# A change to a kernel

A Trainium2 kernel in raw Bass for eight cores. Each change is traced through the code before it is run; then its result is given, and at the end why.

## The inputs

From the reference program:

~~~python
D_MODEL = 1024
BATCH = 4
SEQ = 4096
DEPTH = 1
LRU_WIDTH = D_MODEL // 2
LRU_BLOCKS = 8
LRU_BLOCK_DIM = LRU_WIDTH // LRU_BLOCKS
CONV_WIDTH = 4
RG_C = 8.0
LRU_MIN_RAD = 0.9
LRU_MAX_RAD = 0.999
RET_HEADS = 8
RET_HEAD_DIM = 64
RET_WIDTH = RET_HEADS * RET_HEAD_DIM
CHUNK = 128
ROPE_BASE = 10000.0
D_FF = 4 * D_MODEL
EPS = 1e-6
IN_SPLITS = (LRU_WIDTH, LRU_WIDTH, RET_WIDTH, RET_WIDTH, RET_WIDTH, RET_WIDTH, D_MODEL, D_MODEL)
D_IN = sum(IN_SPLITS)
def setup_inputs(seed: int = 0) -> dict:
    key = jax.random.key(seed)
    ks = jax.random.split(key, 20)
    L = DEPTH
    def nrm(k, shape, fan_in):
        return jax.random.normal(k, shape, jnp.float32) * fan_in ** -0.5
    u = jax.random.uniform(ks[9], (L, LRU_WIDTH), jnp.float32)
    rad2 = u * (LRU_MAX_RAD ** 2 - LRU_MIN_RAD ** 2) + LRU_MIN_RAD ** 2
    a_real = 0.5 * jnp.log(rad2)
    lru_lambda = -jnp.log(jnp.expm1(-a_real))
    return {
        "x": jax.random.normal(ks[0], (BATCH, SEQ, D_MODEL), jnp.float32),
        "norm1_g": 1.0 + 0.05 * jax.random.normal(ks[1], (L, D_MODEL), jnp.float32),
        "w_in": nrm(ks[2], (L, D_MODEL, D_IN), D_MODEL),
        "conv_w": nrm(ks[3], (L, CONV_WIDTH, LRU_WIDTH), CONV_WIDTH),
        "conv_b": 0.02 * jax.random.normal(ks[4], (L, LRU_WIDTH), jnp.float32),
        "lru_wr": nrm(ks[5], (L, LRU_BLOCKS, LRU_BLOCK_DIM, LRU_BLOCK_DIM), LRU_BLOCK_DIM),
        "lru_br": 0.02 * jax.random.normal(ks[6], (L, LRU_BLOCKS, LRU_BLOCK_DIM), jnp.float32),
        "lru_wi": nrm(ks[7], (L, LRU_BLOCKS, LRU_BLOCK_DIM, LRU_BLOCK_DIM), LRU_BLOCK_DIM),
        "lru_bi": 0.02 * jax.random.normal(ks[8], (L, LRU_BLOCKS, LRU_BLOCK_DIM), jnp.float32),
        "lru_lambda": lru_lambda,
        "w_branch_a": nrm(ks[10], (L, LRU_WIDTH, D_MODEL), LRU_WIDTH),
        "w_branch_b": nrm(ks[11], (L, RET_WIDTH, D_MODEL), RET_WIDTH),
        "w_out": nrm(ks[12], (L, D_MODEL, D_MODEL), D_MODEL),
        "norm2_g": 1.0 + 0.05 * jax.random.normal(ks[13], (L, D_MODEL), jnp.float32),
        "w_ff1": nrm(ks[14], (L, D_MODEL, D_FF), D_MODEL),
        "w_ff2": nrm(ks[15], (L, D_FF, D_MODEL), D_FF),
        "norm_f_g": 1.0 + 0.05 * jax.random.normal(ks[16], (D_MODEL,), jnp.float32),
    }
~~~

## The kernel

This version passes the check below. Parts that the changes do not touch are left out, as marked.

~~~python
import contextlib
import math
import numpy as np
import concourse.bass as bass
import concourse.mybir as mybir
from concourse.bass_utils import run_bass_kernel_spmd
F32 = mybir.dt.float32
BF16 = mybir.dt.bfloat16
AF = mybir.ActivationFunctionType
ALU = mybir.AluOpType
AX = mybir.AxisListType
D = 1024
# ... lines 13 to 15 left out
T = 512
NST = TOK // T
NALL = 2 * NST
LAST = NALL - 1
# ... lines 20 to 25 left out
        self.sems = sems
        self.seen = {}
    def wait_ge(self, name, val):
        if self.seen.get(name, 0) < val:
            self.seen[name] = val
            self.e.wait_ge(self.sems[name], val)
def pe_walk(do):
    def stats(nm, st, *chunks):
        for c in chunks:
            do(nm, st, c)
# ... lines 36 to 56 stand in the diff
        do("k", st, 3)
        do("gate", st, 3)
# ... lines 59 to 71 stand in the diff
    do("gate", st, 1)
# ... lines 73 to 80 stand in the diff
    do("v", st, 3)
    do("tq", st, 0)
    do("ga", st, 0)
    do("ga", st, 1)
    do("sc", st, 0)
    do("ga", st, 2)
    do("ga", st, 3)
    do("tq", st, 1)
    for t in range(4):
# ... lines 90 to 117 stand in the diff
                do("n2", st, j - 1)
        if nx:
            do("xa", nx, 0)
# ... lines 121 to 153 left out
def build_nc():
    nc = bass.Bass("TRN2", target_bir_lowering=False)
    def din(name, shape, dt=F32):
        return nc.dram_tensor(name, list(shape), dt, kind="ExternalInput").ap()
# ... lines 158 to 164 left out
    def sb(name, shape, dt=F32):
# ... lines 166 to 168 left out
    def heads(ap):
        return ap.rearrange("p (h d) -> p h d", h=8)
# ... lines 171 to 184 left out
    v_t = [sb(f"v_t{t}", [128, T], BF16) for t in range(4)]
    kdm = [sb(f"kdm{i}", [128, T], BF16) for i in range(2)]
    sgr = [sb(f"sgr{t}", [128, T]) for t in range(4)]
    rt = [[sb(f"rt{i}", [128, T]) for i in range(2)], [sgr[2], sgr[3]]]
    xa_ext = [sb(f"xa_ext{j}", [128, T + 3]) for j in range(4)]
    rl = [sb(f"rl{i}", [128, T]) for i in range(2)]
    gg = [sb(f"gg{i}", [128, T]) for i in range(2)] + [sgr[0], sgr[1]]
    L4b = [sb(f"L4_{i}", [128, T]) for i in range(2)]
    R = sb("R", [128, 3840])
    Rb = R.bitcast(BF16)
    def deep(i):
        return hidf[:, i * T:(i + 1) * T]
# ... lines 197 to 207 left out
    kvt = R[:, 0:T].rearrange("p (j n) -> p j n", j=4)
    tmp2 = R[:, T:2 * T]
    sqr = R[:, 2 * T:3 * T]
# ... lines 211 to 213 left out
    scT = [Rb[:, (10 + 2 * i) * T:(12 + 2 * i) * T].rearrange("p (a j n) -> p a j n", a=2, j=4) for i in range(2)]
# ... lines 215 to 222 stand in the diff
    stbf = [sb(f"stbf{i}", [128, 4, 128], BF16) for i in range(2)]
# ... lines 224 to 244 left out
    PB = [nc.alloc_psum_tensor(f"psP{i}", [128, 512], F32).ap() for i in range(2)]
    FB = [nc.alloc_psum_tensor(f"psF{i}", [128, 512], F32).ap() for i in range(2)]
# ... lines 247 to 254 left out
    for kind, st, i in walk:
        if kind in ("n1", "n2", "nf"):
# ... lines 257 to 259 left out
    for st in range(NALL):
        if st <= NST:
            h_no["n1", st] = len(h_no)
        if st >= NST:
            if st < LAST:
# ... lines 265 to 267 left out
    for st in range(NALL):
# ... lines 269 to 275 stand in the diff
            rope_no[nm, st, t] = len(rope_no)
    def ropes_upto(st):
        return 4 * st + 4 if st < NST else 4 * NST + 8 * (st - NST) + 8
# ... lines 279 to 285 stand in the diff
        held[bank] = u
# ... lines 287 to 294 stand in the diff
        elif kind in ("gate", "sc"):
            fill("X", (kind, st, i))
            fill("Y", (kind, st, i))
        elif kind in ("pa", "pb"):
# ... lines 299 to 304 stand in the diff
        n, c = 4 * st + i, 4 * m + i
        if nm in ("q", "k"):
            return "d_rope", rope_no[u] + 1
        if nm == "v":
            return "a_v", n + 1
        if nm == "gr":
            return "d_gr", c + 1
        if nm == "xa":
# ... lines 313 to 318 stand in the diff
            return "d_kv", st + 1
# ... lines 320 to 323 left out
        if nm == "gate":
# ... lines 325 to 331 left out
        if nm in ("pa", "pb", "wo", "f2"):
# ... lines 333 to 338 left out
        return (tile, BLK[kind] + (i // 4 if kind in ("sa", "sb", "pa", "pb", "wo", "f1", "f2") else 0))
    def finished(kind, st, i):
        m = st - NST
        if kind in ("sa", "sb", "pa", "pb", "wo"):
# ... lines 343 to 350 left out
    for pos, (kind, st, i) in enumerate(walk):
        if kind in BLK:
# ... lines 353 to 360 left out
    for key in w_order:
        if key not in w_place:
            s = min(range(4), key=lambda s: w_end[in_slot[s]][0])
            w_loads.append((key[1], s, in_slot[s], w_end[in_slot[s]][1]))
# ... lines 365 to 371 stand in the diff
        part = "a" if c < 4 else "b" if c < 8 else "c"
        if st > NST + 1:
            return "l_ya" if c < 4 else "l_yb", 16 * (st - NST - 1)
        return f"l_x{part}{st % 2}", 16 * (st // 2 + 1)
# ... lines 376 to 382 stand in the diff
             + ["l_xa0", "l_xa1", "l_xb0", "l_xb1", "l_xc0", "l_xc1", "l_ya", "l_yb", "l_ca", "l_cb", "l_cs", "s_oa", "s_ob"]
             + [f"l_w{i}" for i in range(4)] + [f"l_i{i}" for i in range(4)] + [f"l_c{b}" for b in range(30)])
    stack = contextlib.ExitStack()
    with stack:
        sems = {n: stack.enter_context(nc.semaphore(n)) for n in names}
        block = stack.enter_context(nc.Block())
        @block.sync
        def _(sync):
            q = Queue(sync, sems)
            def load_x(st):
                b = st % 2
                if st >= 2:
                    q.wait_ge("a_sq", stat_no["n1", st - 2, 7] + 1)
                    q.wait_ge("d_h", 8 * h_no["n1", st - 2] + 8)
                sync.dma_start(out=xbuf[b][:, 0:4 * T], in_=x_d[st][:, 0:4 * T]).then_inc(sems[f"l_xa{b}"], 16)
                sync.dma_start(out=xbuf[b][:, 4 * T:8 * T],
                               in_=x_d[st][:, 4 * T:8 * T]).then_inc(sems[f"l_xb{b}"], 16)
# ... lines 400 to 433 left out
        def _(pe):
# ... lines 435 to 439 left out
            def bank(b, u):
                if prior[b, u] is not None:
# ... lines 442 to 450 stand in the diff
                    q.wait_ge("d_one", 1)
# ... lines 452 to 455 left out
            def by_channel(nm, st, i):
# ... lines 457 to 462 left out
                ins.then_inc(sems["pe_" + nm], 1)
            def by_token(nm, st, t):
# ... lines 465 to 470 left out
                ins.then_inc(sems["pe_" + nm], 1)
            def gate(st, j):
# ... lines 473 to 481 left out
            def kv_prefix(st):
                q.wait_ge("p_kdc", 4 * st + 4)
                q.wait_ge("a_v", 4 * st + 4)
# ... lines 485 to 539 left out
            def branch(nm, st, j):
                wab = weights(nm, st, j).rearrange("p (s c n) -> p s c n", s=2, c=4)
                cols = slice((j % 4) * 128, (j % 4 + 1) * 128)
                if nm == "pa":
                    q.wait_ge("p_ya", 4 * (st - NST) + 4)
                else:
                    q.wait_ge("a_yb", 4 * (st - NST) + 4)
# ... lines 547 to 550 left out
                ins.then_inc(sems["pe_" + nm], 1)
            def w_out(st, j):
                w3 = v3(weights("wo", st, j), 8)
                out = two(("wo", st, j))
                for c in range(8):
                    q.wait_ge("p_m", 8 * (st - NST) + c + 1)
# ... lines 557 to 567 left out
            def ffn2(st, z):
                w3 = v3(weights("f2", st, z), 32)
# ... lines 570 to 576 stand in the diff
                if part == 3:
                    ins.then_inc(sems["pe_f2"], 1)
            def do(kind, st, i):
                if kind in ("n1", "n2", "nf"):
                    stat(kind, st, i)
                elif kind in ("xa", "ga", "sa", "sb"):
# ... lines 583 to 607 left out
        def _(a):
            q = Queue(a, sems)
            held_set = [""]
            def tables(*names):
                if held_set[0] not in names:
                    held_set[0] = names[0]
                    a.preload_act_table_set(names[0])
            EXP, SQRT, LN, GELU = ("exp_and_others", "sqrt_and_others", "natural_log_exp_and_others",
                                   "gelu_apprx_tanh_and_others")
            def square(nm, st, c):
                k = stat_no[nm, st, c]
                if nm == "n1":
                    q.wait_ge(*x_in(st, c))
                else:
                    q.wait_ge("d_wo" if nm == "n2" else "d_f2", 8 * (st - NST) + c + 1)
                if k >= 3:
                    q.wait_ge("pe_st", k - 2)
                a.activation(out=sqb[:, k % 3, :], in_=xT[st % 2][:, c, :], func=AF.Square).then_inc(sems["a_sq"], 1)
            def norm(nm, st):
# ... lines 627 to 638 left out
                a.activation(out=rstd[w], in_=SB_, func=AF.Ln, bias=epsc, scale=1.0).then_inc(sems["a_ln"], 1)
                q.wait_ge("a_ln", i + 1)
                a.activation(out=rstd[w], in_=rstd[w], func=AF.Exp, scale=-0.5).then_inc(sems["a_rs"], 1)
            def xa(st, j):
                n = 4 * st + j
                q.wait_ge("pe_xa", n + 1)
# ... lines 645 to 657 stand in the diff
                if n == 0:
# ... lines 659 to 668 left out
                a.activation(out=lru(L2d, L22, st, j), in_=GX, func=AF.Tanh, bias=hbr[:, j:j + 1],
                             scale=0.5).then_inc(sems["a_tr"], 1)
# ... lines 671 to 674 left out
                elif j >= 2:
                    q.wait_ge("p_ya", 4 * m + j - 1)
                else:
                    q.wait_ge("pe_o", 4 * m)
                a.activation(out=lru(L3d, L32, st, j), in_=GY, func=AF.Tanh, bias=hbi[:, j:j + 1],
                             scale=0.5).then_inc(sems["a_ti"], 1)
            def decays(st, j):
                n = 4 * st + j
                L2, L4 = lru(L2d, L22, st, j), lru(L4d, L4b, st, j)
                q.wait_ge("a_tr", n + 1)
                if st > NST:
                    q.wait_ge("d_sc", n - 1)
                elif st > 0:
                    q.wait_ge("d_sc", n - 3)
                tables(EXP, LN)
                a.activation(out=L4, in_=L2, func=AF.Exp, bias=n4sp[:, j:j + 1],
                             scale=n4sp[:, j:j + 1]).then_inc(sems["a_a"], 1)
                a.activation(out=L2, in_=L2, func=AF.Exp, bias=n8sp[:, j:j + 1],
                             scale=n8sp[:, j:j + 1]).then_inc(sems["a_a2"], 1)
            def factor(st, j):
                n = 4 * st + j
                L2 = lru(L2d, L22, st, j)
                q.wait_ge("a_a2", n + 1)
                tables(SQRT)
                a.activation(out=L2, in_=L2, func=AF.Sqrt, bias=sixt, scale=-1.0 / 16.0).then_inc(sems["a_mu"], 1)
            def gelu(st, j):
                m = st - NST
                q.wait_ge("pe_ga", 4 * m + j + 1)
                if m > 0:
                    q.wait_ge("p_ya", 4 * m)
# ... lines 705 to 711 stand in the diff
                q.wait_ge("pe_gr", 4 * m + t + 1)
                q.wait_ge("p_rope", ropes_upto(st))
                if m > 0:
                    q.wait_ge("p_yb", 4 * m)
# ... lines 716 to 722 stand in the diff
                q.wait_ge("pe_tq", c + 1)
                if c >= 1:
                    q.wait_ge("pe_sc", c)
                if st > NST:
                    q.wait_ge("p_ya", 4 * (st - NST) + 4)
                a.copy(out=qTs, in_=pT[:, 0:4, :]).then_inc(sems["a_qt"], 1)
                a.copy(out=kTs, in_=pT[:, 4:8, :]).then_inc(sems["a_kt"], 1)
            def ret_square(st, t):
                c = 4 * (st - NST) + t
# ... lines 732 to 738 stand in the diff
                    q.wait_ge("pe_o", c - 1)
                a.copy(out=stbf[c % 2], in_=st32).then_inc(sems["a_stb"], 1)
            def ret_norm(st, t):
                c = 4 * (st - NST) + t
                q.wait_ge("d_rd", c + 1)
                tables(LN)
                a.activation(out=ssq, in_=ssq, func=AF.Ln, bias=epsc, scale=1.0 / 64.0).then_inc(sems["a_l2"], 1)
                q.wait_ge("a_l2", c + 1)
                a.activation(out=ssq, in_=ssq, func=AF.Exp, bias=lnq, scale=-0.5).then_inc(sems["a_e2"], 1)
            def ret_out(st, t):
                q.wait_ge("pe_ty", 4 * (st - NST) + t + 1)
# ... lines 750 to 771 stand in the diff
                part = slice(half * 4 * T, (half + 1) * 4 * T)
                a.dma_start(out=out_d[m][:, part],
                            in_=xbuf[st % 2][:, part]).then_inc(sems["s_ob" if half else "s_oa"], 16)
# ... lines 775 to 793 stand in the diff
                value(st, 2)
# ... lines 795 to 819 stand in the diff
                qk(st, 0)
                for j in range(4):
                    gelu(st, j)
# ... lines 823 to 865 stand in the diff
                nx = st + 1 if st < LAST else None
                for c in range(8):
                    square("n2", st, c)
                if nx:
                    xa(nx, 0)
# ... lines 871 to 912 left out
            a.activation(out=nsp, in_=lam, func=AF.Exp, scale=-1.0).then_inc(sems["a_sp"], 1)
            q.wait_ge("a_sp", 1)
            q.wait_ge("d_one", 5)
            a.activation(out=nsp, in_=nsp, func=AF.Ln, bias=onec, scale=1.0).then_inc(sems["a_sp"], 1)
# ... lines 917 to 930 left out
        def _(v):
            q = Queue(v, sems)
            def apply_h(nm, st, c):
# ... lines 934 to 947 left out
            def apply_out(st, c):
                q.wait_ge("a_rs", norm_no["nf", st] + 1)
                x = xT[st % 2][:, c, :]
                v.scalar_tensor_tensor(out=x, in0=x, scalar=gf[:, c:c + 1], in1=rstd[0], op0=ALU.mult,
                                       op1=ALU.mult).then_inc(sems["d_xf"], 1)
            def conv(st, j):
                n, xc = 4 * st + j, lru(xc4, xc2, st, j)
                q.wait_ge("a_xa", n + 1)
# ... lines 956 to 964 left out
                v.tensor_scalar(out=xc, in0=xa_ext[j][:, 0:T], scalar1=convw[:, j, 0:1], scalar2=convb[:, j:j + 1],
                                op0=ALU.mult, op1=ALU.add).then_inc(sems["d_cv"], 1)
                for k in range(1, 4):
                    q.wait_ge("d_cv", 4 * n + k)
                    v.scalar_tensor_tensor(out=xc, in0=xa_ext[j][:, k:k + T], scalar=convw[:, j, k:k + 1], in1=xc,
                                           op0=ALU.mult, op1=ALU.add).then_inc(sems["d_cv"], 1)
            def gated(st, j):
                L3 = lru(L3d, L32, st, j)
                q.wait_ge("a_ti", 4 * st + j + 1)
                v.scalar_tensor_tensor(out=L3, in0=L3, scalar=1.0, in1=lru(xc4, xc2, st, j), op0=ALU.add,
                                       op1=ALU.mult).then_inc(sems["d_u"], 1)
            def scan(st, j):
                n, L3 = 4 * st + j, lru(L3d, L32, st, j)
                q.wait_ge("p_um", n + 1)
                q.wait_ge("a_a", n + 1)
                if st > 0:
                    q.wait_ge("p_hs", n - 3)
                if st == NST:
                    q.wait_ge("d_flag", 1)
                v.tensor_tensor_scan(out=L3, data0=lru(L4d, L4b, st, j), data1=L3, initial=hstate[:, j:j + 1],
                                     op0=ALU.mult, op1=ALU.add).then_inc(sems["d_sc"], 1)
            def rope(nm, st, t):
# ... lines 987 to 993 stand in the diff
                q.wait_ge("pe_" + nm, 4 * (st if nm == "k" else st - NST) + t + 1)
# ... lines 995 to 999 left out
                v.tensor_tensor(out=heads(r1), in0=P3, in1=cs, op=ALU.mult).then_inc(sems["d_r1"], 1)
                v.tensor_tensor(out=heads(r2)[:, :, 0:32], in0=P3[:, :, 32:64], in1=s_lo,
                                op=ALU.mult).then_inc(sems["d_r1"], 1)
                v.tensor_tensor(out=heads(r2)[:, :, 32:64], in0=P3[:, :, 0:32], in1=s_hi,
                                op=ALU.mult).then_inc(sems["d_rope"], 1)
            def state_add(i, u):
                q.wait_ge("pe_kv", i + 1)
# ... lines 1007 to 1013 stand in the diff
# ... lines 1014 to 1019 left out
                v.tensor_tensor(out=st32, in0=st32, in1=kvt, op=ALU.add).then_inc(sems["d_st"], 1)
# ... lines 1021 to 1027 stand in the diff
                q.wait_ge("l_cb", 16)
                q.wait_ge("a_kt", c + 1)
                if st > NST:
                    q.wait_ge("p_ya", 4 * (st - NST) + 4)
# ... lines 1032 to 1040 left out
            def ret_sum(st, t):
                q.wait_ge("a_s2", 4 * (st - NST) + t + 1)
                v.tensor_reduce(out=ssq, in_=heads(sqr), op=ALU.add, axis=AX.X).then_inc(sems["d_rd"], 1)
            def ret_scale(st, t):
                c = 4 * (st - NST) + t
# ... lines 1046 to 1057 stand in the diff
                                       op1=ALU.mult).then_inc(sems["d_" + nm], 1)
# ... lines 1059 to 1065 stand in the diff
                    state_add(st - 1, ("kvp", st - 1, 0))
                rope("k", st, 0)
                conv(st, 1)
# ... lines 1069 to 1107 stand in the diff
                decayed_scores(st, 0)
# ... lines 1109 to 1119 left out
            def merge(st):
# ... lines 1121 to 1134 stand in the diff
                        apply_h("n1", nx, j)
            def ffn(st):
                nx = st + 1 if st < LAST else None
                for c in range(8):
                    apply_h("n2", st, c)
# ... lines 1140 to 1220 left out
        def _(p):
            q = Queue(p, sems)
            def load_x(st):
                b = st % 2
                q.wait_ge("s_oa", 16 * (st - 2 - NST + 1))
                p.dma_start(out=xbuf[b][:, 0:4 * T], in_=x_d[st][:, 0:4 * T]).then_inc(sems["l_ya"], 16)
                q.wait_ge("s_ob", 16 * (st - 2 - NST + 1))
                q.wait_ge("d_rope", ropes_upto(st - 2))
                p.dma_start(out=xbuf[b][:, 4 * T:XW], in_=x_d[st][:, 4 * T:XW]).then_inc(sems["l_yb"], 16)
            def conv_bf16(st, j):
# ... lines 1231 to 1242 left out
            def gated_in(st, j):
                n, L3 = 4 * st + j, lru(L3d, L32, st, j)
                q.wait_ge("d_u", n + 1)
                q.wait_ge("a_mu", n + 1)
                p.tensor_tensor(out=L3, in0=L3, in1=lru(L2d, L22, st, j), op=ALU.mult).then_inc(sems["p_um"], 1)
            def carry(st, j):
                q.wait_ge("d_sc", 4 * st + j + 1)
                p.tensor_copy(out=hstate[:, j:j + 1],
                              in_=lru(L3d, L32, st, j)[:, T - 1:T]).then_inc(sems["p_hs"], 1)
            def lru_out(st, j):
# ... lines 1253 to 1257 left out
                p.tensor_tensor(out=yaT[:, j, :], in0=gg[j], in1=lru(L3d, L32, st, j),
                                op=ALU.mult).then_inc(sems["p_ya"], 1)
            def rope(nm, st, t):
                i = rope_no[nm, st, t]
                r1, r2 = rt[i % 2]
                q.wait_ge("d_rope", i + 1)
                if st == NST and nm == "q":
                    q.wait_ge("pe_kv", NST)
                if st > NST:
                    q.wait_ge("pe_tq", 4 * (st - NST))
                if st > 0 and nm == "k":
                    q.wait_ge("p_kdc", 4 * (st - 1) + t + 1)
                p.tensor_tensor(out=(q_r if nm == "q" else k_r)[t], in0=r1, in1=r2,
                                op=ALU.add).then_inc(sems["p_rope"], 1)
# ... lines 1272 to 1284 left out
            def state_decay(st, t):
                c = 4 * (st - NST) + t
                q.wait_ge("d_st", NST + c)
                q.wait_ge("a_stb", c + 1)
                p.tensor_tensor(out=st32, in0=st32, in1=cdec.unsqueeze(2).broadcast_to([128, 4, 128]),
                                op=ALU.mult).then_inc(sems["p_st"], 1)
            def ret_gate(st, t):
# ... lines 1292 to 1296 left out
                p.tensor_tensor(out=ybt, in0=tmp2, in1=sgr[t], op=ALU.mult).then_inc(sems["p_yb"], 1)
            def merge_sum(st, j):
# ... lines 1299 to 1305 stand in the diff
                if u == 0:
                    q.wait_ge("pe_wo", 8 * (st - NST) + 8)
                    q.wait_ge("p_m", 8 * (st - NST) + 8)
                    q.wait_ge("p_ya", 4)
                p.tensor_tensor(out=hid[:, u, :], in0=rl[u % 2], in1=rl[u % 2], op=ALU.mult).then_inc(sems["p_hid"], 1)
            def prefix(st):
                conv_bf16(st, 0)
                rope("k", st, 0)
# ... lines 1314 to 1316 left out
                cast(3)
                conv_bf16(st, 1)
# ... lines 1319 to 1350 stand in the diff
                    carry(st, j)
                    lru_out(st, j)
                for t in range(4):
                    state_decay(st, t)
                    ret_gate(st, t)
# ... lines 1356 to 1365 stand in the diff
                nx = st + 1 if st < LAST else None
                for u in range(32):
                    hidden(st, u)
                    if st == NST and u in (0, 4, 8, 11, 14, 18, 22, 26):
                        cast(1)
# ... lines 1371 to 1406 left out
            def cast(count):
                for _i in range(count):
                    b = casts.pop(0)
                    p.dma_start(out=scr[b], in_=wblk[b]).then_inc(sems[f"l_c{b}"], 16)
# ... lines 1411 to 1484 left out
    for core in range(8):
# ... lines 1486 to 1503 left out
    for core in range(8):
# ... lines 1505 to 1508 left out
~~~

## The check

Each version is built for the chip and then run in the instruction-level simulator with its race detector on. The run must end, and the outputs must be finite and agree with the reference within bounds. A version can fail by a data race, a semaphore race, a deadlock, NaN or inf, wrong values, a read of memory that it has not written, or a refusal by the build. The simulator fills memory that was never written with NaN and refuses most reads of bytes that still belong to an earlier tile.

## Change 1, to the kernel above

~~~diff
--- before.py
+++ after.py
@@ -36,21 +36,20 @@
     stats("n1", 0, *range(8))
     for st in range(NST):
         do("xa", st, 0)
+        do("xa", st, 1)
         if st > 0:
             do("kvp", st - 1, 0)
         do("k", st, 0)
-        do("xa", st, 1)
         do("v", st, 0)
-        stats("n1", st + 1, 0, 1)
         do("xa", st, 2)
-        stats("n1", st + 1, 2, 3)
+        do("xa", st, 3)
         do("k", st, 1)
-        stats("n1", st + 1, 4, 5)
-        do("xa", st, 3)
+        stats("n1", st + 1, 0, 1, 2)
+        do("v", st, 1)
+        stats("n1", st + 1, 3, 4, 5)
+        do("k", st, 2)
         stats("n1", st + 1, 6, 7)
-        do("v", st, 1)
         do("gate", st, 0)
-        do("k", st, 2)
         do("gate", st, 1)
         do("v", st, 2)
         do("gate", st, 2)
@@ -59,13 +58,13 @@
         do("v", st, 3)
     st = NST
     do("xa", st, 0)
+    do("xa", st, 1)
     do("kvp", st - 1, 0)
     do("k", st, 0)
-    do("xa", st, 1)
     do("xa", st, 2)
-    do("k", st, 1)
     do("xa", st, 3)
     do("q", st, 0)
+    do("k", st, 1)
     do("v", st, 0)
     do("gate", st, 0)
     do("q", st, 1)
@@ -73,8 +72,8 @@
     do("v", st, 1)
     do("gate", st, 2)
     do("k", st, 2)
+    do("gate", st, 3)
     do("q", st, 2)
-    do("gate", st, 3)
     do("v", st, 2)
     do("k", st, 3)
     do("q", st, 3)
@@ -90,28 +89,44 @@
         do("gr", st, t)
     do("sc", st, 1)
     do("okv", st, 0)
+    do("sa", st, 0)
     do("tq", st, 2)
+    do("sa", st, 1)
     do("ty", st, 0)
     do("sc", st, 2)
+    do("sa", st, 2)
     do("okv", st, 1)
+    do("sa", st, 3)
     do("tq", st, 3)
+    do("sa", st, 4)
     do("ty", st, 1)
     do("sc", st, 3)
+    do("sa", st, 5)
     do("okv", st, 2)
+    do("sa", st, 6)
     do("ty", st, 2)
+    do("sa", st, 7)
     do("okv", st, 3)
+    do("sb", st, 0)
+    do("sb", st, 1)
     do("ty", st, 3)
+    do("sb", st, 2)
     for st in range(NST, NALL):
         nx = st + 1 if st < LAST else None
+        if st > NST:
+            for j in range(8):
+                do("sa", st, j)
+                if j == 0:
+                    do("nf", st - 1, 7)
+            for j in range(3):
+                do("sb", st, j)
         for j in range(8):
-            do("sa", st, j)
-            if j == 0 and st > NST:
-                do("nf", st - 1, 7)
-            do("sb", st, j)
             do("pa", st, j)
             do("pb", st, j)
-            if nx and j >= 5:
-                stats("n1", nx, *((0, 1, 2, 3), (4, 5), (6, 7))[j - 5])
+            if j < 5:
+                do("sb", st, j + 3)
+            if nx and j >= 4:
+                stats("n1", nx, 2 * j - 8, 2 * j - 7)
         for j in range(8):
             do("wo", st, j)
             if j >= 1:
@@ -215,8 +230,8 @@
     ybt = Rb[:, 14 * T:15 * T]
     stage = R[:, 0:1664]
     mT = hid[:, 0:8, :]
-    siga = [deep(4 + i) for i in range(2)]
-    sigb = [deep(6 + i) for i in range(2)]
+    siga = [deep(i) for i in (14, 15, 4, 5, 6, 7, 12, 13)]
+    sigb = [deep(i) for i in (8, 9, 10, 11)]
     kdp = q_r
     ssq = sb("ssq", [128, 8])
     st32 = sb("st32", [128, 4, 128])
@@ -269,7 +284,7 @@
         if st < NST:
             order = [("k", t) for t in range(4)]
         elif st == NST:
-            order = [("k", 0), ("k", 1), ("q", 0), ("q", 1), ("k", 2), ("q", 2), ("k", 3), ("q", 3)]
+            order = [(nm, t) for t in range(4) for nm in ("k", "q")]
         else:
             order = [("q", t) for t in range(4)] + [("k", t) for t in range(4)]
         for nm, t in order:
@@ -279,7 +294,7 @@
     bank_no = {}
     prior = {}
     held = {}
-    turns = {"P": 0, "F": 0}
+    turns = {"P": 0, "F": 0, "all": 0}
     def fill(bank, u):
         bank_no[u] = bank
         prior[bank, u] = held.get(bank)
@@ -287,8 +302,12 @@
     for kind, st, i in walk:
         if kind in ("q", "k", "v", "gr", "xa", "ga", "kvp", "sa", "sb", "okv"):
             for nm in (("o", "kv") if kind == "okv" else (kind,)):
-                fill(("P", turns["P"] % 2), (nm, st, i))
-                turns["P"] += 1
+                if st < NST or st == NST and (kind != "sb" or i < 3):
+                    fill((("P", 0), ("F", 0), ("P", 1), ("F", 1))[turns["all"] % 4], (nm, st, i))
+                    turns["all"] += 1
+                else:
+                    fill(("P", turns["P"] % 2), (nm, st, i))
+                    turns["P"] += 1
         elif kind in ("wo", "f1") or kind == "f2" and i % 4 == 0:
             fill(("F", turns["F"] % 2), (kind, st, i if kind != "f2" else i // 4))
             turns["F"] += 1
@@ -299,6 +318,9 @@
             fill("X" if kind == "pa" else "Y", (kind, st, i))
         elif kind in ("tq", "ty"):
             fill("T", (kind, st, i))
+    def psum(u):
+        b = bank_no[u]
+        return (PB if b[0] == "P" else FB)[b[1]]
     def evicted(bank, u):
         nm, st, i = u
         m = st - NST
@@ -313,6 +335,8 @@
             return "a_xa", n + 1
         if nm == "ga":
             return "a_gg", c + 1
+        if m == 0 and (nm == "sa" or nm == "sb" and i < 3):
+            return "a_raw", i + 1 if nm == "sa" else 8 + i + 1
         if nm in ("sa", "sb"):
             return "a_" + nm, 8 * m + i + 1
         if nm == "kvp":
@@ -365,7 +389,7 @@
             w_uses[s] += 1
             w_place[key] = (s, "l_w%d" % s, 16 * w_uses[s])
             in_slot[s] = key
-    CAST_REST = [2, 1, 5, 10, 6, 8, 11, 7, 9] + list(range(12, 30))
+    CAST_REST = [2, 1, 5, 6, 7, 8, 10, 9, 11] + list(range(12, 30))
     def h1(st):
         return H[st % 2] if st < NST else H[0]
     def x_in(st, c):
@@ -376,7 +400,7 @@
     names = (["pe_st", "pe_q", "pe_k", "pe_v", "pe_xa", "pe_ga", "pe_gr", "pe_gtr", "pe_gti", "pe_tq", "pe_sc",
               "pe_o", "pe_kv", "pe_ty", "pe_sa", "pe_sb", "pe_pa", "pe_pb", "pe_wo", "pe_f1", "pe_f2"]
              + ["a_sq", "a_ln", "a_rs", "a_xa", "a_gg", "a_v", "a_gr", "a_tr", "a_ti", "a_a", "a_a2", "a_mu",
-                "a_qt", "a_kt", "a_s2", "a_l2", "a_e2", "a_stb", "a_yb", "a_sa", "a_sb", "a_rl", "a_sp"]
+                "a_qt", "a_kt", "a_s2", "a_l2", "a_e2", "a_stb", "a_yb", "a_sa", "a_sb", "a_raw", "a_rl", "a_sp"]
              + ["d_one", "d_zero", "d_par", "d_h", "d_xf", "d_cv", "d_u", "d_sc", "d_flag", "d_r1", "d_rope", "d_gr",
                 "d_qd", "d_sct", "d_kv", "d_st", "d_rd", "d_t2", "d_pa", "d_pb", "d_wo", "d_f2"]
              + ["p_cst", "p_h", "p_xcb", "p_um", "p_hs", "p_ya", "p_rope", "p_kdc", "p_st", "p_yb", "p_m", "p_hid"]
@@ -442,9 +466,8 @@
                     name, val = evicted(b, prior[b, u])
                     q.wait_ge(name, val)
             def two(u):
-                b = bank_no[u]
-                bank(b, u)
-                return (PB if b[0] == "P" else FB)[b[1]]
+                bank(bank_no[u], u)
+                return psum(u)
             def stat(nm, st, c):
                 i, k = norm_no[nm, st], stat_no[nm, st, c]
                 if k == 0:
@@ -570,7 +593,7 @@
                 j, part = z // 4, z % 4
                 if part == 0:
                     two(("f2", st, j))
-                out = FB[bank_no["f2", st, j][1]]
+                out = psum(("f2", st, j))
                 for f in range(8 * part, 8 * part + 8):
                     q.wait_ge("p_hid", 32 * (st - NST) + f + 1)
                     ins = pe.matmul(out, lhsT=w3[:, f, :], rhs=hid[:, f, :], start=(f == 0), stop=(f == 31))
@@ -645,13 +668,13 @@
                 if st > 0:
                     q.wait_ge("d_cv", 4 * (n - 4) + 4)
                     q.wait_ge("p_h", n - 3)
-                a.copy(out=xa_ext[j][:, 3:T + 3], in_=PB[bank_no["xa", st, j][1]]).then_inc(sems["a_xa"], 1)
+                a.copy(out=xa_ext[j][:, 3:T + 3], in_=psum(("xa", st, j))).then_inc(sems["a_xa"], 1)
             def value(st, t):
                 n = 4 * st + t
                 q.wait_ge("pe_v", n + 1)
                 if st > 0:
                     q.wait_ge("pe_kv", st if st <= NST else NST + 4 * (st - 1 - NST) + t + 1)
-                a.copy(out=v_t[t], in_=PB[bank_no["v", st, t][1]]).then_inc(sems["a_v"], 1)
+                a.copy(out=v_t[t], in_=psum(("v", st, t))).then_inc(sems["a_v"], 1)
             def gates(st, j):
                 n, m = 4 * st + j, st - NST
                 q.wait_ge("pe_gtr", n + 1)
@@ -705,7 +728,7 @@
                     if j >= 2:
                         q.wait_ge("p_yb", 4 * m)
                 tables(GELU)
-                a.activation(out=gg[j], in_=PB[bank_no["ga", st, j][1]],
+                a.activation(out=gg[j], in_=psum(("ga", st, j)),
                              func=AF.Gelu_apprx_tanh).then_inc(sems["a_gg"], 1)
             def gr_tanh(st, t):
                 m = st - NST
@@ -716,7 +739,7 @@
                 if t < 2:
                     q.wait_ge("p_ya", 4 * m + 2 + t + 1)
                 tables(EXP, GELU)
-                a.activation(out=sgr[t], in_=PB[bank_no["gr", st, t][1]], func=AF.Tanh,
+                a.activation(out=sgr[t], in_=psum(("gr", st, t)), func=AF.Tanh,
                              scale=0.5).then_inc(sems["a_gr"], 1)
             def qk(st, t):
                 c = 4 * (st - NST) + t
@@ -732,7 +755,7 @@
                 q.wait_ge("pe_o", c + 1)
                 if c >= 1:
                     q.wait_ge("d_rd", c)
-                a.activation(out=sqr, in_=PB[bank_no["o", st, t][1]], func=AF.Square).then_inc(sems["a_s2"], 1)
+                a.activation(out=sqr, in_=psum(("o", st, t)), func=AF.Square).then_inc(sems["a_s2"], 1)
             def state_bf16(c):
                 q.wait_ge("d_st", NST + c)
                 if c >= 2:
@@ -750,22 +773,31 @@
                 if st > NST:
                     q.wait_ge("pe_pb", 8 * (st - NST))
                 a.copy(out=ybT[:, :, t * 128:(t + 1) * 128], in_=pT[:, 0:4, :]).then_inc(sems["a_yb"], 1)
+            def gate_place(nm, st, j):
+                if st == NST and (nm == "sa" or j < 3):
+                    q.wait_ge("p_ya", 4)
+                if nm == "sb" and j >= 4:
+                    q.wait_ge("p_m", 8 * (st - NST) + j - 3)
+                return siga[j] if nm == "sa" else sigb[j % 4]
+            def raw_gate(nm, st, j):
+                q.wait_ge("pe_" + nm, j + 1)
+                a.copy(out=gate_place(nm, st, j), in_=psum((nm, st, j))).then_inc(sems["a_raw"], 1)
+            def tanh_in_place(nm, st, j):
+                q.wait_ge("a_raw", j + 1 if nm == "sa" else 8 + j + 1)
+                g = gate_place(nm, st, j)
+                tables(EXP, GELU)
+                a.activation(out=g, in_=g, func=AF.Tanh, scale=0.5).then_inc(sems["a_" + nm], 1)
             def merge_gate(nm, st, j):
-                n = 8 * (st - NST) + j
-                q.wait_ge("pe_" + nm, n + 1)
-                if j < 2:
-                    q.wait_ge("p_ya", 4 * (st - NST) + 4)
-                if n >= 2:
-                    q.wait_ge("p_m", n - 1)
+                q.wait_ge("pe_" + nm, 8 * (st - NST) + j + 1)
+                g = gate_place(nm, st, j)
                 tables(EXP, GELU)
-                a.activation(out=(siga if nm == "sa" else sigb)[j % 2], in_=PB[bank_no[nm, st, j][1]], func=AF.Tanh,
-                             scale=0.5).then_inc(sems["a_" + nm], 1)
+                a.activation(out=g, in_=psum((nm, st, j)), func=AF.Tanh, scale=0.5).then_inc(sems["a_" + nm], 1)
             def relu(st, u):
                 n = 32 * (st - NST) + u
                 q.wait_ge("pe_f1", n + 1)
                 if n >= 2:
                     q.wait_ge("p_hid", n - 1)
-                a.activation(out=rl[u % 2], in_=FB[bank_no["f1", st, u][1]], func=AF.Relu).then_inc(sems["a_rl"], 1)
+                a.activation(out=rl[u % 2], in_=psum(("f1", st, u)), func=AF.Relu).then_inc(sems["a_rl"], 1)
             def store(st, half):
                 m = st - NST
                 q.wait_ge("d_xf", 8 * m + 4 * half + 4)
@@ -775,19 +807,30 @@
             def prefix(st):
                 nx = st + 1
                 xa(st, 0)
+                if st > 0:
+                    decays(st - 1, 0)
+                xa(st, 1)
+                if st > 0:
+                    decays(st - 1, 1)
+                value(st, 0)
                 square("n1", nx, 0)
+                if st > 0:
+                    decays(st - 1, 2)
+                xa(st, 2)
                 square("n1", nx, 1)
-                xa(st, 1)
+                if st > 0:
+                    decays(st - 1, 3)
                 square("n1", nx, 2)
-                value(st, 0)
+                if st > 0:
+                    for j in range(4):
+                        factor(st - 1, j)
+                xa(st, 3)
                 square("n1", nx, 3)
-                xa(st, 2)
                 square("n1", nx, 4)
                 square("n1", nx, 5)
-                xa(st, 3)
+                value(st, 1)
                 square("n1", nx, 6)
                 square("n1", nx, 7)
-                value(st, 1)
                 norm("n1", nx)
                 gates(st, 0)
                 gates(st, 1)
@@ -795,25 +838,27 @@
                 gates(st, 2)
                 gates(st, 3)
                 value(st, 3)
+            def first_main(st):
+                xa(st, 0)
+                decays(st - 1, 0)
+                decays(st - 1, 1)
+                xa(st, 1)
+                decays(st - 1, 2)
+                decays(st - 1, 3)
+                xa(st, 2)
                 for j in range(4):
-                    decays(st, j)
-                for j in range(4):
-                    factor(st, j)
-            def first_main(st):
-                for j in range(4):
-                    xa(st, j)
+                    factor(st - 1, j)
+                xa(st, 3)
                 state_bf16(0)
                 value(st, 0)
                 gates(st, 0)
                 gates(st, 1)
                 value(st, 1)
                 gates(st, 2)
-                decays(st, 0)
-                decays(st, 1)
                 gates(st, 3)
                 value(st, 2)
-                decays(st, 2)
-                decays(st, 3)
+                for j in range(4):
+                    decays(st, j)
                 value(st, 3)
                 for j in range(4):
                     factor(st, j)
@@ -823,43 +868,62 @@
                 qk(st, 1)
                 for t in range(4):
                     gr_tanh(st, t)
-                for t in range(4):
-                    ret_square(st, t)
-                    state_bf16(t + 1)
-                    ret_norm(st, t)
-                    if t < 2:
-                        qk(st, t + 2)
-                    ret_out(st, t)
+                ret_square(st, 0)
+                state_bf16(1)
+                ret_norm(st, 0)
+                raw_gate("sa", st, 0)
+                qk(st, 2)
+                raw_gate("sa", st, 1)
+                ret_out(st, 0)
+                raw_gate("sa", st, 2)
+                ret_square(st, 1)
+                state_bf16(2)
+                ret_norm(st, 1)
+                raw_gate("sa", st, 3)
+                qk(st, 3)
+                raw_gate("sa", st, 4)
+                ret_out(st, 1)
+                raw_gate("sa", st, 5)
+                ret_square(st, 2)
+                state_bf16(3)
+                ret_norm(st, 2)
+                raw_gate("sa", st, 6)
+                ret_out(st, 2)
+                raw_gate("sa", st, 7)
+                ret_square(st, 3)
+                state_bf16(4)
+                ret_norm(st, 3)
+                raw_gate("sb", st, 0)
+                raw_gate("sb", st, 1)
+                ret_out(st, 3)
+                raw_gate("sb", st, 2)
             def merge(st):
                 pv = st - 1 if st > NST else None
                 nx = st + 1 if st < LAST else None
                 if pv:
                     square("nf", pv, 7)
                     norm("nf", pv)
-                for j in range(5):
-                    merge_gate("sa", st, j)
-                    merge_gate("sb", st, j)
-                    if pv and j in (1, 2):
-                        store(pv, j - 1)
-                merge_gate("sa", st, 5)
-                if nx:
-                    square("n1", nx, 0)
-                merge_gate("sb", st, 5)
-                if nx:
-                    square("n1", nx, 1)
-                    square("n1", nx, 2)
-                    square("n1", nx, 3)
-                merge_gate("sa", st, 6)
-                if nx:
-                    square("n1", nx, 4)
-                merge_gate("sb", st, 6)
-                if nx:
-                    square("n1", nx, 5)
-                merge_gate("sa", st, 7)
+                    for j in range(8):
+                        merge_gate("sa", st, j)
+                        if j in (5, 7):
+                            store(pv, 0 if j == 5 else 1)
+                    for j in range(3):
+                        merge_gate("sb", st, j)
+                else:
+                    tanh_in_place("sa", st, 0)
+                    tanh_in_place("sb", st, 0)
+                    tanh_in_place("sa", st, 1)
+                    tanh_in_place("sb", st, 1)
+                    tanh_in_place("sb", st, 2)
+                for j in range(8):
+                    if not pv and j < 6:
+                        tanh_in_place("sa", st, j + 2)
+                    if j < 5:
+                        merge_gate("sb", st, j + 3)
+                    if nx and j >= 2:
+                        square("n1", nx, j - 2)
                 if nx:
                     square("n1", nx, 6)
-                merge_gate("sb", st, 7)
-                if nx:
                     square("n1", nx, 7)
                     norm("n1", nx)
             def ffn(st):
@@ -987,7 +1051,7 @@
                 u = (nm, st, t)
                 i = rope_no[u]
                 r1, r2 = rt[i % 2]
-                P3 = heads(PB[bank_no[u][1]])
+                P3 = heads(psum(u))
                 cs = cos_s[st % 2][:, t, :].unsqueeze(1).broadcast_to([128, 8, 64])
                 s_lo = sin_s[st % 2][:, t, 0:32].unsqueeze(1).broadcast_to([128, 8, 32])
                 s_hi = sin_s[st % 2][:, t, 32:64].unsqueeze(1).broadcast_to([128, 8, 32])
@@ -1007,7 +1071,7 @@
                 q.wait_ge("p_cst", 4)
                 if i >= NST + 4:
                     q.wait_ge("p_ya", 4 * ((i - NST) // 4) + 4)
-                v.tensor_tensor(out=kvt, in0=PB[bank_no[u][1]].rearrange("p (j n) -> p j n", j=4),
+                v.tensor_tensor(out=kvt, in0=psum(u).rearrange("p (j n) -> p j n", j=4),
                                 in1=maskbd.rearrange("p (j n) -> p j n", j=4),
                                 op=ALU.mult).then_inc(sems["d_kv"], 1)
                 q.wait_ge("d_kv", i + 1)
@@ -1021,7 +1085,7 @@
             def silu(st, t):
                 c = 4 * (st - NST) + t
                 q.wait_ge("a_gr", c + 1)
-                v.scalar_tensor_tensor(out=sgr[t], in0=sgr[t], scalar=1.0, in1=PB[bank_no["gr", st, t][1]],
+                v.scalar_tensor_tensor(out=sgr[t], in0=sgr[t], scalar=1.0, in1=psum(("gr", st, t)),
                                        op0=ALU.add, op1=ALU.mult).then_inc(sems["d_gr"], 1)
             def decayed_q(st, t):
                 c = 4 * (st - NST) + t
@@ -1046,12 +1110,12 @@
                 q.wait_ge("a_e2", c + 1)
                 if c >= 1:
                     q.wait_ge("p_yb", c)
-                v.tensor_tensor(out=heads(tmp2), in0=heads(PB[bank_no["o", st, t][1]]),
+                v.tensor_tensor(out=heads(tmp2), in0=heads(psum(("o", st, t))),
                                 in1=ssq.unsqueeze(2).broadcast_to([128, 8, 64]),
                                 op=ALU.mult).then_inc(sems["d_t2"], 1)
             def gated_branch(nm, st, j):
                 n = 8 * (st - NST) + j
-                s = (siga if nm == "pa" else sigb)[j % 2]
+                s = siga[j] if nm == "pa" else sigb[j % 4]
                 q.wait_ge("pe_" + nm, n + 1)
                 q.wait_ge("a_sa" if nm == "pa" else "a_sb", n + 1)
                 v.scalar_tensor_tensor(out=s, in0=s, scalar=1.0, in1=GX if nm == "pa" else GY, op0=ALU.add,
@@ -1059,7 +1123,7 @@
             def residual(nm, st, j):
                 q.wait_ge("pe_" + nm, 8 * (st - NST) + j + 1)
                 x = xT[st % 2][:, j, :]
-                v.tensor_tensor(out=x, in0=FB[bank_no[nm, st, j][1]], in1=x, op=ALU.add).then_inc(sems["d_" + nm], 1)
+                v.tensor_tensor(out=x, in0=psum((nm, st, j)), in1=x, op=ALU.add).then_inc(sems["d_" + nm], 1)
             def prefix(st):
                 conv(st, 0)
                 if st > 0:
@@ -1069,39 +1133,40 @@
                 conv(st, 2)
                 rope("k", st, 1)
                 conv(st, 3)
-                for c in range(4):
+                if st > 0:
+                    for j in range(4):
+                        scan(st - 1, j)
+                for c in range(8):
                     apply_h("n1", st + 1, c)
                 rope("k", st, 2)
                 gated(st, 0)
                 gated(st, 1)
-                for c in range(4, 8):
-                    apply_h("n1", st + 1, c)
                 rope("k", st, 3)
                 gated(st, 2)
                 gated(st, 3)
+            def first_main(st):
+                conv(st, 0)
+                rope("k", st, 0)
+                conv(st, 1)
+                conv(st, 2)
+                state_add(st - 1, ("kvp", st - 1, 0))
+                rope("q", st, 0)
+                conv(st, 3)
+                rope("k", st, 1)
                 for j in range(4):
-                    scan(st, j)
-            def first_main(st):
+                    scan(st - 1, j)
+                rope("q", st, 1)
+                gated(st, 0)
+                gated(st, 1)
+                rope("k", st, 2)
+                gated(st, 2)
+                rope("q", st, 2)
+                gated(st, 3)
+                rope("k", st, 3)
                 q.wait_ge("p_hs", 4 * NST)
                 v.tensor_scalar(out=hstate, in0=hstate, scalar1=flag, scalar2=None,
                                 op0=ALU.mult).then_inc(sems["d_flag"], 1)
-                conv(st, 0)
-                state_add(st - 1, ("kvp", st - 1, 0))
-                rope("k", st, 0)
-                conv(st, 1)
-                conv(st, 2)
-                rope("k", st, 1)
-                conv(st, 3)
-                rope("q", st, 0)
-                gated(st, 0)
-                rope("q", st, 1)
-                gated(st, 1)
-                rope("k", st, 2)
-                rope("q", st, 2)
-                gated(st, 2)
-                rope("k", st, 3)
                 rope("q", st, 3)
-                gated(st, 3)
                 for j in range(4):
                     scan(st, j)
                 decayed_q(st, 0)
@@ -1121,14 +1186,11 @@
                 pv = st - 1 if st > NST else None
                 nx = st + 1 if st < LAST else None
                 if pv:
-                    for c in range(4):
+                    for c in range(8):
                         apply_out(pv, c)
                 for j in range(8):
                     gated_branch("pa", st, j)
                     gated_branch("pb", st, j)
-                    if pv and j == 0:
-                        for c in range(4, 8):
-                            apply_out(pv, c)
                 for j in range(8):
                     residual("wo", st, j)
                     if nx:
@@ -1299,7 +1361,7 @@
                 n = 8 * (st - NST) + j
                 q.wait_ge("d_pa", n + 1)
                 q.wait_ge("d_pb", n + 1)
-                p.tensor_tensor(out=mT[:, j, :], in0=siga[j % 2], in1=sigb[j % 2],
+                p.tensor_tensor(out=mT[:, j, :], in0=siga[j], in1=sigb[j % 4],
                                 op=ALU.add).then_inc(sems["p_m"], 1)
             def hidden(st, u):
                 q.wait_ge("a_rl", 32 * (st - NST) + u + 1)
@@ -1319,32 +1381,42 @@
                 conv_bf16(st, 2)
                 rope("k", st, 1)
                 decayed_k(st, 1)
+                if st > 0:
+                    gated_in(st - 1, 0)
+                    gated_in(st - 1, 1)
                 conv_bf16(st, 3)
+                if st > 0:
+                    gated_in(st - 1, 2)
+                    gated_in(st - 1, 3)
+                    for j in range(4):
+                        carry(st - 1, j)
                 rope("k", st, 2)
                 decayed_k(st, 2)
                 rope("k", st, 3)
                 decayed_k(st, 3)
-                for j in range(4):
-                    gated_in(st, j)
-                for j in range(4):
-                    carry(st, j)
             def first_main(st):
                 conv_bf16(st, 0)
                 rope("k", st, 0)
+                cast(2)
                 conv_bf16(st, 1)
                 conv_bf16(st, 2)
+                rope("q", st, 0)
+                gated_in(st - 1, 0)
+                gated_in(st - 1, 1)
+                conv_bf16(st, 3)
                 rope("k", st, 1)
-                conv_bf16(st, 3)
-                cast(2)
-                rope("q", st, 0)
+                gated_in(st - 1, 2)
+                gated_in(st - 1, 3)
+                for j in range(4):
+                    carry(st - 1, j)
                 rope("q", st, 1)
                 rope("k", st, 2)
                 rope("q", st, 2)
                 rope("k", st, 3)
                 rope("q", st, 3)
+                cast(2)
                 for j in range(4):
                     gated_in(st, j)
-                cast(2)
                 decayed_k(st, 0)
                 decayed_k(st, 1)
                 for j in range(4):
@@ -1356,10 +1428,10 @@
                     if t < 2:
                         decayed_k(st, t + 2)
             def merge(st):
+                if NST < st < LAST:
+                    load_x(st + 1)
                 for j in range(8):
                     merge_sum(st, j)
-                    if j == 2 and NST < st < LAST:
-                        load_x(st + 1)
                     if st == NST and j in (0, 3, 6):
                         cast(1)
             def ffn(st):
~~~

### Trace

1. The hunks, in order:
- `pe_walk`: prefix and first-main order; at st = NST, `sa` 0-7 and `sb` 0-2 move among `okv`/`ty`; the merge loop now runs `sb` three ahead of `pa`/`pb`.
- `siga` gets eight deep slots (14,15,4-7,12,13), `sigb` four (8-11).
- `rope_no` order at NST: k,q alternating.
- Banks: a four-way rotation P0,F0,P1,F1 (`turns["all"]`) up to `sb` 2 of NST; helper `psum(u)`.
- `evicted`: `a_raw` for m = 0; new semaphore `a_raw`; `CAST_REST` reordered.
- ACT: `decays`/`factor` of st-1 move into the next supertile; `raw_gate`, `tanh_in_place`, `gate_place`.
- DVE: scans and the flag multiply move; all `apply_out` come first. Pool: `gated_in`, `carry`, `cast`, `load_x` move.

2. Bank rotation in a prefix with st > 0. Units: xa0, xa1, kvp, k0, v0, xa2, xa3, k1, v1, k2, v2, k3, v3. Each takes the bank of the unit four before it: v0 after xa0, xa2 after xa1, xa3 after kvp, k1 after k0, v1 after v0, k2 after xa2, v2 after xa3, k3 after k1, v3 after v1. st = 0 has twelve units, later ones thirteen, so the bank shifts but the predecessor rule holds. `held[bank] = u` records it, and `evicted` names the reader's semaphore. Every reader now uses `psum(u)`, F banks included. A stale `PB[...]` among the printed readers? xa, v, ga, gr, o, sa/sb, rope, kv, silu and ret_scale are all converted.

3. Can PE stall in that prefix? xa3 waits `d_kv` from `state_add`, second on DVE after conv0; of this prefix's units conv0 needs only xa0. ACT `square("n1", nx, 3)` needs stat 0, which PE issues after k1; k1 waits k0's rope, which needs no such square. Stats 6,7 stand after k2, whose bank waits `a_xa`. `norm` then releases the eight `apply_h`. No cycle.

4. Deferred LRU, st = 1. ACT: xa0, decays(0,0), xa1, and so on; factors before xa3. Pool: `gated_in(0,0)` and `gated_in(0,1)` after `decayed_k(1,1)`; then `conv_bf16(1,3)`, `gated_in` 2 and 3, and `carry`. DVE: conv3, then scans of st 0. Scan waits `p_um`, which needs `d_u` (made in the previous trip) and `a_mu`. `conv_bf16(1,3)` needs conv3, ahead of the scans on DVE. Carry waits `d_sc`. All advance. Scan(0,j) at st-1 = 0 takes no `p_hs` wait; at st-1 = 1, n-3 = j+2 is supplied by the preceding carries.

5. Are L2 and L3 overwritten too soon? `gates(st,j)` writes slots that `gated_in(st-1,j)` and `carry(st-1,j)` read. Formerly conv_bf16(st,0) on Pool followed carry(st-1,3), so `pe_gtr` alone could imply those reads had ended. Now `carry` follows `conv_bf16(st,3)`, so that implication is lost and an explicit wait is needed. Lines 659-668 and 671-674 are left out; the visible `elif j >= 2` shows a first wait branch for early supertiles exists, but not its value. This stays open; nothing printed shows a fault.

6. L4 closes: `decays(st)` waits `d_sc >= n-3`, i.e. the scan of the same slot one supertile earlier. xc keeps its printed order: gated(st-1,j) is still ahead of conv(st,j) on DVE.

7. First main. Units: xa0, xa1, kvp, k0, xa2, xa3, q0, k1, v0, q1, v1, k2, q2, v2, k3, q3, v3. q0 waits kvp (`d_kv`), v1 waits q0's rope, v2 q1's, v3 q2's. DVE order k0,q0,k1,q1,k2,q2,k3,q3 equals `rope_no` and Pool's order, so `d_rope`/`p_rope` counts match. Pool `rope q0` waits `pe_kv >= NST`, earlier in the walk. Does DVE's scan block Pool? Scan follows rope k1; Pool needs rope k1, then gated_in 2,3, whose `a_mu` comes before xa3 on ACT. No cycle. gated(2) follows rope k2 while gate2 precedes k2 on PE; gated(3) follows rope q2 and gate3 precedes q2. Both advance.

8. Flag: `q.wait_ge("p_hs", 4 * NST)` now waits for carry(NST-1,3), which Pool issues before rope q1. The multiply follows the scans of NST-1, and scan(NST) waits `d_flag`. Correct state, masked once.

9. The `okv` stretch, taking gr0 as bank 0: o0=0, kv0=1, sa0=2, sa1=3, sa2=0 (after o0), o1=1, kv1=2, sa3=3, sa4=0, sa5=1 (after o1), o2=2, kv2=3, sa6=0, sa7=1, o3=2, kv3=3, sb0=0, sb1=1, sb2=2 (after o3). sa2 stands after ty0, sa5 after ty1 and sb2 after ty3, so the retention output has already left those banks if ty consumes the gated result. ACT order is square, state, norm, raw 0, qk 2, raw 1, ret_out 0, raw 2: the PE order. `a_raw` reaches 1..8 for sa and 9..11 for sb, exactly `evicted`'s values.

10. Hid slots. mT is hid 0-7, deep 0-3; siga and sigb fill deep 4-15 with no repeat. At NST `gate_place` waits `p_ya` 4; lru_out(3) follows every scan and gated_in of NST. sb3 has no such test, but ACT has already waited for `p_ya` 4. For st > NST, could siga overwrite hid while f2 reads it? `merge_gate` waits `pe_sa`; ACT's `square("nf", pv, 7)` also waits `d_f2` for the last block, hence after all f2 matmuls. sigb reuse: j=4 waits `p_m` 1, j=7 waits 4, the merge_sum of j-4. `hidden` waits `p_m` 8 before rewriting the area. Lines 197-207, the deep map, are left out; the `p_ya` guard matches the old one.

11. `tanh_in_place` waits `a_raw` before reading its own engine's write, and counts `a_sa` 1..8 and `a_sb` 1..3; merge_gate sb 3-7 continue to 8. `gated_branch` n+1 matches. In a merge trip j=1, sb4 waits p_m 1: pa0/pb0 precede it on PE and their gates are ready. At j=5 ACT has sa7 done and square 3 needs stat 0, issued by PE at j=4. pa4/pb4 need only earlier d_pa/d_pb. No cycle.

12. Merge st > NST: Pool `load_x(st+1)` waits `s_oa >= 16*(st-NST)`, the store of pv; ACT issues stores after sa5 and sa7, and sa waits no Pool semaphore. DVE's eight apply_out need only norm nf, whose stat 7 follows sa0 on PE. ACT's first p_m wait, sb4, comes after both stores. It drains.

13. Casts: counts are unchanged, as is the set of blocks; the order serves sa and sb earlier. Slot choice and release follow the new walk through `w_end`; the middle of that code is left out. Tanh uses fp32 SBUF in place, legal for ACT, and the Trainium skill's PSUM page bars Pool and DMA from PSUM; no new Pool operand lies there.

14. Forecast: the riskiest new access is the gates' write over L2/L3 whose readers were deferred, resting on unseen waits; the riskiest printed one, siga over hid, closes by `q.wait_ge("p_ya", 4)` and `pe_sa`. No fault is established, so passing is expected, with a data race as the main alternative.

Verdict before the run: it passes the check (chance of passing: 73 in 100).

### Result

The version passed the check. It also gave the right result on a Trainium2 chip.

## Why change 1 passed

A near version failed with a data race:

~~~text
RaceCondition: Single-core race (core 0)
READ(sb_hid) without proper synchronization with prior op WRITE(sb_hid) which is Activation instruction #245, but this READ is only synchronized with Activation instructions through #244.
Prior Instruction I-7248 : ACT Activation out=[dt.float32@sb_hid_set+4608:[[8192, 128], [1, 512]]] in=[dt.float32@sb_hid_set+4608:[[8192, 128], [1, 512]], 0, 0.5, 0] func=ActivationFunctionType.Tanh  update:S[a_sb]++1
[cut]
~~~

From that version to this one:

~~~diff
--- before.py
+++ after.py
@@ -910,9 +910,13 @@
                     for j in range(3):
                         merge_gate("sb", st, j)
+                else:
+                    tanh_in_place("sa", st, 0)
+                    tanh_in_place("sb", st, 0)
+                    tanh_in_place("sa", st, 1)
+                    tanh_in_place("sb", st, 1)
+                    tanh_in_place("sb", st, 2)
                 for j in range(8):
-                    if not pv:
-                        tanh_in_place("sa", st, j)
-                        if j < 3:
-                            tanh_in_place("sb", st, j)
+                    if not pv and j < 6:
+                        tanh_in_place("sa", st, j + 2)
                     if j < 5:
                         merge_gate("sb", st, j + 3)
~~~

The easiest place to break it was the order in which ACT raises `a_sb` at st = NST. `gated_branch` for `pb` waits `a_sb` at `n + 1`, so the count must rise in index order of j.

In this version `tanh_in_place("sb", st, 0)`, `("sb", st, 1)` and `("sb", st, 2)` all stand before the loop. `merge_gate("sb", st, j + 3)` in the loop then supplies counts 4 to 8, and count j + 1 always means gate j.

The near version interleaved them inside the loop: sb0, sb3, sb1, sb4, sb2. Count 2 came from sb3, so the reader of sb1 could pass its wait before sb1's tanh.

The message fits. Offset 4608 is 9 × 512, which is `deep(9)`, that is `sigb[1]`. The write is an in-place Tanh updating `a_sb`. The reader is likely `gated_branch("pb", st, 1)`. Instruction #244 is likely sa1's tanh, which `pa` 1 had waited for through `a_sa`, with sb1 just behind as #245.

The rule comes from the code: a counting wait names the n-th increment, not a particular tile. The message confirms it.

The trace in hindsight. The forecast was right. Step 11 closed the deciding point, `a_sb` "1..3; merge_gate sb 3-7 continue to 8", though step 14 ranked other accesses as riskier.

False: step 4, "n-3 = j+2"; at st-1 = 1, n = 4 + j, so it is j + 1. Step 10, "the `p_ya` guard matches the old one": the old wait stood for every st with j < 2, the new one only at st == NST. Step 11, "pa4/pb4 need only earlier d_pa/d_pb": j = 4 begins a new weight block (`i // 4` in `block_of`), so `weights` in `branch` also waits for that block's `l_w` load.

Step 5 rested on left-out gate waits, step 10 on the unseen deep map and step 13 on unseen slot release. The pass shows no race there in the simulator; the chip gave the right result.

To carry over. When a change splits one producer into two kinds of instruction raising the same semaphore, list the increments in issue order and check that the n-th is the tile which the wait for n reads.
